# Recurrent, attention and feed-forward layers with product-key expert retrieval

A Trainium2 kernel in raw Bass, and a series of changes to it. Each change is traced through the code, then its result is given.

The sync engine streams weights by DMA into the four-slot ring `wring` and the two-slot buffer `fw`, and the tensor engine multiplies them into the PSUM tensors `ps_a` to `ps_d`. The scalar engine applies activations and copies out of PSUM, the vector engine does norms, gating and the expert dot products and sums, and gpsimd gathers expert rows into the eight-slot ring `rows` through the two halves of `idx_now`. Each engine keeps a `Lane` of `Counter` objects, whose `const` plus loop-register terms, less `back`, give the value that their waits ask for. `Lane.loop` asserts that every counter advances by what the loop declares. Opening raises of `chunk_done`, `gate_done`, `up_done`, `down_done` and `row_used` stand for ring slots that are free at the start.

## The inputs

The reference program's inputs, by name, type and shape:

~~~text
x: float32 [1, 256, 1024]
mem: float32 [1, 256, 1024]
ffn1_gate: float32 [2, 1024, 2816]
ffn1_up: float32 [2, 1024, 2816]
ffn1_down: float32 [2, 2816, 1024]
w_in: float32 [2, 1024, 3072]
conv_w: float32 [2, 3, 256]
rec_lb: float32 [2, 512]
rec_norm_g: float32 [2, 512]
pool_w: float32 [2, 4, 64, 64]
pool_scale: float32 [2, 256]
w_out: float32 [2, 1024, 1024]
ca_q: float32 [2, 1024, 1024]
ca_k: float32 [2, 1024, 1024]
ca_v: float32 [2, 1024, 1024]
ca_o: float32 [2, 1024, 1024]
ffn2_gate: float32 [2, 1024, 2816]
ffn2_up: float32 [2, 1024, 2816]
ffn2_down: float32 [2, 2816, 1024]
ln_g: float32 [2, 4, 1024]
ln_b: float32 [2, 4, 1024]
c_2: float32 [1, 1024]
ctx_2: float32 [1, 256, 1024]
c_ctx_2: float32 [1024]
ada_w_2: float32 [2, 1024, 6144]
ada_b_2: float32 [2, 6144]
norm1_gain_2: float32 [2, 1024]
norm2_gain_2: float32 [2, 1024]
w_qkv_2: float32 [2, 1024, 1536]
q_norm_gain_2: float32 [2, 128]
k_norm_gain_2: float32 [2, 128]
w_o_2: float32 [2, 1024, 1024]
attn_sinks_2: float32 [1, 8]
peer_w_q_2: float32 [2, 1024, 2048]
peer_sub_keys_2: float32 [2, 2, 128, 128]
peer_u_2: float32 [2, 16384, 1024]
peer_v_2: float32 [2, 16384, 1024]
~~~

## The kernel

This version passes the check below. Parts that the changes do not touch are left out, as marked.

~~~python
from contextlib import ExitStack, contextmanager
import numpy as np
import concourse.bass as bass
from concourse import mybir
F32 = mybir.dt.float32
BF16 = mybir.dt.bfloat16
U32 = mybir.dt.uint32
U8 = mybir.dt.uint8
ALU = mybir.AluOpType
ACT = mybir.ActivationFunctionType
AX = mybir.AxisListType.X
P = 128
D = 1024
KT = D // P
T = 256
NB = T // P
L = 2
FT = 2816 // P
ALPHA = (2.0 * L) ** 0.25
LN_EPS = 1e-5
RMS_EPS = 1e-6
CHUNK = 64
REC_H = 4
CA_H = 4
CA_SCALE = 256.0 ** -0.5
HEADS = 8
GROUPS = 2
REP = HEADS // GROUPS
SCALE = 128.0 ** -0.5
N_KEYS = 128
N_EXPERTS = N_KEYS * N_KEYS
PEER_H = 8
TOPK = 16
SLOTS = PEER_H * TOPK
LOWEST = -3.0e38
NEG = -1e30
WR = 4
MIX_CHUNKS = 64
ADA_CHUNKS, QKV_CHUNKS, WO_CHUNKS, PQ_CHUNKS = 48, 12, 8, 16
SECOND_CHUNKS = ADA_CHUNKS + QKV_CHUNKS + WO_CHUNKS + PQ_CHUNKS
GR = 8
FT_STEP = 4
FT_TURNS = (FT - 2) // FT_STEP
HEAD_SLOTS = GR
FT_SLOTS = (SLOTS - HEAD_SLOTS) // (FT_TURNS * FT_STEP)
TURN_SLOTS = FT_SLOTS * FT_STEP
assert HEAD_SLOTS + TURN_SLOTS * FT_TURNS == SLOTS and TURN_SLOTS % GR == 0
CONSTS = dict(ident=128, mean_d=128, rot=128, cos=256, sin=256, rcount=512, restart=256,
              iota=16)
FIRST = dict(ln_g=32, ln_b=32, conv_w=6, lb=4, omlb=4, norm_g=4, pool_scale=2, pool_w=256)
SECOND = dict(ada_b=L * 48, gain1=L * 8, gain2=L * 8, q_gain=L, k_gain=L, sinks=8, c=16)
def columns(parts):
    at, out = 0, {}
    for name, n in parts.items():
        out[name] = (at, n)
        at += n
    return out, at
class Counter:
    def __init__(self, lane, sem):
        self.lane, self.sem, self.const = lane, sem, 0
    def value(self, back=0):
        v = self.const - back
        for reg, per in self.lane.loops:
            if per.get(self):
                v = reg * per[self] + v
        return v
    def inc(self, ins, by=1):
        ins.then_inc(self.sem, by)
        self.const += by
        return ins
    def take(self, by=1, back=0):
        self.const += by
        self.lane.eng.wait_ge(self.sem, self.value(back))
    def wait(self, back=0):
        self.lane.eng.wait_ge(self.sem, self.value(back))
class Lane:
    def __init__(self, eng, sems):
        self.eng, self.sems, self.loops, self.made = eng, sems, [], {}
    def __getitem__(self, name):
        if name not in self.made:
            self.made[name] = Counter(self, self.sems[name])
        return self.made[name]
    @contextmanager
    def loop(self, n, **per):
        per = {self[name]: by for name, by in per.items()}
        begun = {c: c.const for c in self.made.values()}
        with self.eng.Fori(0, n) as reg:
            self.loops.append((reg, per))
            yield reg
            self.loops.pop()
        for c in self.made.values():
            moved = c.const - begun.get(c, 0)
            assert moved == per.get(c, 0), (c.sem, moved, per.get(c, 0))
            c.const += (n - 1) * moved
SEMS = """consts_in window_in vecs_in masks_in x_in mem_in ctx_in subk_in weights_0 weights_1 weights_2 weights_3 chunk_done
gate_in_0 gate_in_1 up_in_0 up_in_1 down_in_0 down_in_1 gate_done up_done down_done silu_done hidden_done
acc_done resid_done mean_done centred_done square_done var_done std_done scaled_done h_done layer_vecs lb_max lb_exp eps_set
z_done f_done log_done decay_done exp_done qk_done level_done level_taken o_done o_square_done o_ms_done o_std_done
pooled_sums pool_mm_done pooled_done conv_done rec_done
cs_done cmax_done cexp_done cprob_done cpt_done cpt_taken co_done co_taken
c_silu ada_done mods_done sq2_done ms2_done std2_done norm2_done mod2_done qkv_taken qk_sq_done qk_ms_done qk_std_done
qk_normed rot_done roped s_done s_taken s_max sink_exp s_exp s_prob pt_done pt_taken pv_done pv_taken wo_done x_added
tm_done tm_taken pq_taken sc_done sc_taken top_ready top_exp idx_done idx_now_done dots_done gelu_done
rows_0 rows_1 rows_2 rows_3 rows_4 rows_5 rows_6 rows_7 row_used pout_done po_tm_done x_final
zeros_set pool_pause dve_pause act_step dve_step pool_step stored""".split()
def program(nc, a, out):
    with ExitStack() as ctx:
        sems = {n: ctx.enter_context(nc.semaphore(n)) for n in SEMS}
        def sb(name, cols, dt=F32):
            return ctx.enter_context(nc.sbuf_tensor(name, [P, cols], dt))
        def view(tile, at, *dims):
            n = int(np.prod(dims))
            names = [f"d{i}" for i in range(len(dims))]
            if len(dims) == 1:
                return tile[:, at:at + n]
            return tile[:, at:at + n].rearrange(f"p ({' '.join(names)}) -> p {' '.join(names)}",
                                                **dict(zip(names[1:], dims[1:])))
        x_t = view(sb("x_t", KT * T), 0, KT, T)
        mem_tile = sb("mem_t", KT * T)
# ... lines 120 to 122 left out
        h_tm = view(sb("h_tm", NB * D), 0, NB, D)
        rows = view(sb("rows", GR * D), 0, GR, D)
        fw = view(sb("fw", 2 * 3 * D), 0, 2, 3, D)
        wring = view(sb("wring", WR * D), 0, WR, D)
        keys_t = view(sb("keys_t", GROUPS * 2 * T), 0, GROUPS, 2 * T)
        vals_tile = sb("vals", 4 * T)
# ... lines 129 to 141 left out
        idx = view(sb("idx", NB * SLOTS, U32), 0, NB, SLOTS)
        idx_now = view(sb("idx_now", 2 * GR, U32), 0, 2, GR)
        gates = view(sb("gates", NB * SLOTS), 0, NB, SLOTS)
        dots = sb("dots", SLOTS)
# ... lines 146 to 154 left out
        def const(name, *dims):
            at, n = cc[name]
            return view(consts, at, *(dims or (n,)))
# ... lines 158 to 160 left out
        def vec(tile, where, name, i=0, n=1):
            at = where[name][0] + i
            return tile[:, at:at + n]
# ... lines 164 to 198 left out
        cand = view(arena, 8192, PEER_H, TOPK, TOPK)
        onehot = [view(arena, 10240 + 2048 * i, PEER_H, TOPK, TOPK) for i in range(2)]
        cand2 = view(arena, 14336, PEER_H, TOPK * TOPK)
        pscore2 = view(arena, 16384, 2 * PEER_H, N_KEYS)
        top_v = view(arena, 18432, 2 * PEER_H, TOPK)
        top_iu = arena[:, 18688:18944].bitcast(U32).rearrange("p (j k) -> p j k", k=TOPK)
        pos_u = arena[:, 3200:3584].bitcast(U32)
        ps_a = ctx.enter_context(nc.psum_tensor("ps_a", [P, 2048], F32))
        ps_b = ctx.enter_context(nc.psum_tensor("ps_b", [P, 1024], F32))
        ps_c = ctx.enter_context(nc.psum_tensor("ps_c", [P, 512], F32))
        ps_d = ctx.enter_context(nc.psum_tensor("ps_d", [P, 512], F32))
        acc_t = view(ps_a, 0, KT, T)
        block = ctx.enter_context(nc.Block())
        @block.sync
        def _(eng):
            sp = Lane(eng, sems)
            for name, tile, n in (("consts", consts, n_consts), ("vecs2", second, n_second)):
                eng.dma_start(tile[:, :], a[name]).then_inc(sems["consts_in" if name == "consts" else "vecs_in"], 16)
            eng.dma_start(ctx_t, a["ctx_t"]).then_inc(sems["ctx_in"], 16)
            eng.dma_start(subk, a["subk"]).then_inc(sems["subk_in"], 16)
            eng.dma_start(first[:, :], a["vecs1"]).then_inc(sems["vecs_in"], 16)
            eng.dma_start(masks_in[:, :], a["masks"]).then_inc(sems["masks_in"], 16)
            eng.dma_start(x_t, a["x_t"]).then_inc(sems["x_in"], 16)
            eng.dma_start(mem_t, a["mem_t"]).then_inc(sems["mem_in"], 16)
            def chunk_loads(src, at, n):
                def load(s, row):
                    sp["chunk_done"].take()
                    sp[f"weights_{s}"].inc(eng.dma_start(wring[:, s, :], row), 16)
                turns = n // WR
                per = {f"weights_{s}": 16 for s in range(WR)}
                if turns > 2:
                    with sp.loop(turns, chunk_done=WR, **per) as i:
                        for s in range(WR):
                            load(s, src[bass.ds(i * WR + (at + s), 1), :, :].rearrange("a p c -> (a p) c"))
                else:
                    for j in range(n):
                        load(j % WR, src[bass.ds(at + j, 1), :, :].rearrange("a p c -> (a p) c"))
            def ff_loads(tile, ft, part):
                sp[("gate_done", "up_done", "down_done")[part]].take()
                sp[f"{('gate', 'up', 'down')[part]}_in_{ft % 2}"].inc(eng.dma_start(
                    fw[:, ft % 2, part, :], a["ffn"][bass.ds(tile, 1), part, :, :].rearrange("a p c -> (a p) c")), 16)
            chunk_loads(a["second_w"], 0, SECOND_CHUNKS)
            chunk_loads(a["second_w"], SECOND_CHUNKS, ADA_CHUNKS)
            ff_per = {f"{n}_in_{s}": 16 for n in ("gate", "up", "down") for s in range(2)}
            ff_turn = {k: 16 * FT_STEP // 2 for k in ff_per} | dict(gate_done=FT_STEP, up_done=FT_STEP,
                                                                    down_done=FT_STEP)
            ff_layer = {k: 16 * FT for k in ff_per} | dict(gate_done=2 * FT, up_done=2 * FT, down_done=2 * FT)
            with sp.loop(L, chunk_done=MIX_CHUNKS, **{f"weights_{s}": 16 * MIX_CHUNKS // WR for s in range(WR)},
                         **ff_layer) as l:
                for w in range(2):
                    for ft in range(2):
                        for part in range(3):
                            ff_loads(l * (2 * FT) + (w * FT + ft), ft, part)
                    if w == 0:
                        chunk_loads(a["mix_w"], l * MIX_CHUNKS, WR)
                    else:
                        chunk_loads(a["mix_w"], l * MIX_CHUNKS + (MIX_CHUNKS - WR), WR)
                    with sp.loop(FT_TURNS, **ff_turn) as i:
                        for ft in range(FT_STEP):
                            for part in range(3):
                                ff_loads(l * (2 * FT) + (w * FT + 2 + ft) + i * FT_STEP, ft, part)
                    if w == 0:
                        chunk_loads(a["mix_w"], l * MIX_CHUNKS + WR, MIX_CHUNKS - 2 * WR)
            chunk_loads(a["second_w"], ADA_CHUNKS, SECOND_CHUNKS - ADA_CHUNKS)
            chunk_loads(a["second_w"], SECOND_CHUNKS + ADA_CHUNKS + 8, 4)
            sp["chunk_done"].wait()
            eng.dma_start(window, a["window"]).then_inc(sems["window_in"], 16)
            chunk_loads(a["second_w"], SECOND_CHUNKS + ADA_CHUNKS, SECOND_CHUNKS - ADA_CHUNKS)
            sp["x_final"].take(3)
            eng.dma_start(out, x_t).then_inc(sems["stored"], 16)
            eng.wait_ge(sems["stored"], 16)
        @block.gpsimd
        def _(eng):
            po = Lane(eng, sems)
            G = nc.gpsimd
            def pause():
                eng.sem_inc(sems["pool_pause"], 1)
            def gather(table, where, base=None):
                per = {f"rows_{s}": 32 for s in range(GR)}
                with po.loop(SLOTS // (2 * GR), row_used=2 * GR, idx_now_done=2, **per) as i:
                    for half in range(2):
                        po["row_used"].wait()
                        po["idx_now_done"].inc(G.tensor_copy(
                            idx_now[:, half, :], where[:, bass.ds(i * (2 * GR) + half * GR, GR)]))
                        po["idx_now_done"].wait()
                        for s in range(GR):
                            po["row_used"].take()
                            pause()
                            po[f"rows_{s}"].inc(G.indirect_dma_start(
                                rows[:, s, :], None, table,
                                bass.IndirectOffsetOnAxis(ap=idx_now[:, half, s:s + 1], axis=0)), 16)
            def pooling():
                def step(ins):
                    po["pool_step"].inc(ins)
                    po["pool_step"].wait()
                po["z_done"].take(10)
                s0, s1 = pool_s
                src, n = pool_u, 1
                for g, dst in enumerate((s0, s1, s0, s1)):
                    step(G.tensor_tensor(dst[:, :, 2 * n - 1:], src[:, :, 2 * n - 1:],
                                         src[:, :, n - 1:T + 16 - n], ALU.add))
                    t, half = g // 2, slice(64 * (g % 2), 64 * (g % 2) + 64)
                    step(G.tensor_tensor(pool_p[half, t, :], dst[half, t, 16:], rcount[half, t, :], ALU.mult))
                    last = G.tensor_tensor(pool_p[half, t, :], pool_p[half, t, :], pool_u[half, t, 16:], ALU.subtract)
                    if g < 3:
                        step(last)
                    src, n = dst, 2 * n
                po["pooled_sums"].inc(last)
                po["pooled_sums"].wait()
                pause()
                po["z_done"].const += 14
            slots = dict(row_used=2 * SLOTS, idx_now_done=4 * SLOTS // (2 * GR),
                         **{f"rows_{s}": 64 * SLOTS // (2 * GR) for s in range(GR)})
            po["idx_done"].take(2)
            with po.loop(L, z_done=24, pooled_sums=1, pool_step=11, **slots) as l:
                where = idx[:, bass.ds(l, 1), :].rearrange("p a s -> p (a s)")
                gather(a["peer_u"], where)
                pooling()
                gather(a["peer_v"], where)
            with po.loop(L, idx_done=2, **{k: 2 * v for k, v in slots.items()}):
                po["idx_done"].take(2)
                pause()
                for b in range(NB):
                    gather(a["peer_u"], idx[:, b, :])
                    gather(a["peer_v"], idx[:, b, :])
        @block.tensor
        def _(eng):
            pe = Lane(eng, sems)
            mm = nc.tensor.matmul
            def chunk(s):
                pe[f"weights_{s}"].take(16)
                return wring[:, s, :]
            def acc_groups(src, act_ready=None):
                for j in range(KT):
                    w = chunk(j % WR)
                    for k in range(KT):
                        if j == 0 and act_ready:
                            act_ready(k)
                        ins = mm(acc_t[:, j, :], w[:, k * P:(k + 1) * P], src[:, k, :], start=k == 0, stop=k == KT - 1)
                    pe["chunk_done"].inc(ins)
            def fm_group(c, bank, src, act_ready=None):
                for t in range(2):
                    w = chunk((c + t) % WR)
                    for k in range(KT):
                        if t == 0 and act_ready:
                            act_ready(k)
                        ins = mm(bank[:, t * T:(t + 1) * T], w[:, k * P:(k + 1) * P], src[:, k, :],
                                 start=k == 0, stop=k == KT - 1)
                    pe["chunk_done"].inc(ins)
            def tm_group(c, bank, src):
                w = [chunk((c + t) % WR) for t in range(2)]
                for b in range(NB):
                    for k in range(KT):
                        ins = mm(bank[:, b * T:(b + 1) * T], src[:, k, b * P:(b + 1) * P],
                                 w[k // 4][:, (k % 4) * T:(k % 4 + 1) * T], start=k == 0, stop=k == KT - 1)
                        if b == NB - 1 and k in (3, 7):
                            pe["chunk_done"].inc(ins)
            def mean_of(src, bank, weights, ready, n_ready):
                for k in range(KT):
                    if k % (KT // n_ready) == 0:
                        ready.take()
                    ins = mm(bank, weights, src[:, k, :], start=k == 0, stop=k == KT - 1)
                return ins
            def ada(l):
                with pe.loop(ADA_CHUNKS // WR, chunk_done=WR, **{f"weights_{s}": 16 for s in range(WR)}) as i:
                    for s in range(WR):
                        w = chunk(s)
                        for k in range(KT):
                            ins = mm(ps_d[:, bass.ds(i * (2 * WR) + 2 * s, 2)], w[:, k * P:(k + 1) * P],
                                     cond[:, 2 * k:2 * k + 2], start=k == 0, stop=k == KT - 1)
                        pe["chunk_done"].inc(ins)
            def rms():
                pe["ms2_done"].inc(mean_of(sq2, ps_c[:, 0:T], mean_d, pe["sq2_done"], 4))
            def mod_ready(k):
                pe["mod2_done"].take()
# ... lines 374 to 387 left out
            def qk_stats(banks):
                for j, bank in banks:
                    pe["qk_sq_done"].take()
                    ins = mm(bank, mean_d, view(arena, 9216 + 512 * j, 512), start=True, stop=True)
                pe["qk_ms_done"].inc(ins)
            qk_banks = [(j, ps_a[:, j * 512:(j + 1) * 512]) for j in range(4)] + [(4, ps_d[:, :])]
            def rotate():
                pe["qk_normed"].take()
                for j, bank in qk_banks:
                    ins = mm(bank, rot, view(arena, 6656 + 512 * j, 512), start=True, stop=True)
                pe["rot_done"].inc(ins)
# ... lines 399 to 401 left out
                def unit_scores(u):
                    b, g = u // GROUPS, u % GROUPS
                    if u:
                        pe["s_taken"].take()
                    for r in range(REP):
                        ins = mm(ps_a[:, r * 512:r * 512 + n], qk_n[:, REP * g + r, b * P:(b + 1) * P],
                                 keys_t[:, g, 0:n], start=True, stop=True)
                    pe["s_done"].inc(ins)
# ... lines 410 to 431 left out
            def project_out():
                acc_groups(o_t)
# ... lines 434 to 447 left out
                pe["tm_taken"].take()
                for b in range(NB):
                    if b:
                        pe["sc_taken"].take()
                    for j in range(2 * PEER_H):
                        ins = mm(ps_a[:, j * N_KEYS:(j + 1) * N_KEYS], pq_t[:, j, b * P:(b + 1) * P],
                                 subk[:, l, j % 2, :], start=True, stop=True)
                    pe["sc_done"].inc(ins)
                pe["sc_taken"].take()
            def finish():
                pe["pout_done"].take(NB)
                for k in range(KT):
                    for b in range(NB):
                        ins = nc.tensor.transpose(acc_t[:, k, b * P:(b + 1) * P], h_tm[:, b, k * P:(k + 1) * P], ident)
                pe["po_tm_done"].inc(ins)
            eng.sem_inc(sems["chunk_done"], WR)
            for n in ("gate_done", "up_done", "down_done"):
                eng.sem_inc(sems[n], 2)
            eng.wait_ge(sems["consts_in"], 16)
            eng.wait_ge(sems["subk_in"], 16)
            pe["c_silu"].take()
            ada(0)
            rms()
            qkv(True)
            qk_stats(qk_banks)
            attention([0, 1])
            project_out()
            peer_scores(0)
            ada(1)
            eng.wait_ge(sems["x_in"], 16)
            eng.wait_ge(sems["mem_in"], 16)
            eng.wait_ge(sems["zeros_set"], 1)
            def feed_forward(h_ready):
# ... lines 481 to 483 left out
                def gate_up(ft, first=False):
                    bank = ps_b[:, (ft % 2) * 512:(ft % 2 + 1) * 512]
                    for part, name in enumerate(("gate", "up")):
                        pe[f"{name}_in_{ft % 2}"].take(16)
                        for k in range(KT):
                            if first and part == 0:
                                h_ready(k)
                            ins = mm(bank[:, part * T:(part + 1) * T], fw[:, ft % 2, part, k * P:(k + 1) * P],
                                     x_t[:, k, :], start=k == 0, stop=k == KT - 1)
                        pe[f"{name}_done"].inc(ins)
                def down(ft, last=False):
                    pe["hidden_done"].take()
                    pe[f"down_in_{ft % 2}"].take(16)
                    for j in range(KT):
                        ins = mm(acc_t[:, j, :], fw[:, ft % 2, 2, j * P:(j + 1) * P], hidden[:, ft % 2, :],
                                 start=False, stop=last, skip_group_check=True)
                        if j == KT - 1:
                            pe["down_done"].inc(ins)
                gate_up(0, True)
                per = {f"{n}_in_{s}": 16 * FT_STEP // 2 for n in ("gate", "up", "down") for s in range(2)}
                with pe.loop(FT_TURNS, hidden_done=FT_STEP, gate_done=FT_STEP, up_done=FT_STEP, down_done=FT_STEP,
                             **per):
                    for q in range(FT_STEP):
# ... lines 507 to 511 left out
            def layer_norm():
                pe["mean_done"].inc(mean_of(resid, ps_c[:, 0:T], mean_d, pe["resid_done"], 4))
                pe["var_done"].inc(mean_of(sq, ps_d[:, 0:T], mean_d, pe["square_done"], 4))
            def h_take(k):
                pe["h_done"].take()
            def h_have(k):
                if k == 0:
                    pe["h_done"].wait()
            ff = {f"{n}_in_{s}": 16 * FT for n in ("gate", "up", "down") for s in range(2)}
            with pe.loop(L, chunk_done=MIX_CHUNKS, **{f"weights_{s}": 16 * MIX_CHUNKS // WR for s in range(WR)},
# ... lines 522 to 528 left out
                def group(g, c, src, ready=None, tm=False):
                    if g:
                        pe["z_done"].wait(1)
                    bank = ps_b[:, (g % 2) * 512:(g % 2 + 1) * 512]
                    if tm:
                        tm_group(c, bank, src)
                    else:
                        fm_group(c, bank, src, ready)
                    pe["z_done"].const += 1
# ... lines 538 to 555 left out
                pe["level_taken"].take(2)
                pe["z_done"].wait(0)
                for h in range(REC_H):
                    o = ps_a[:, 1024 + h * T:1024 + (h + 1) * T]
# ... lines 560 to 582 left out
                for g in range(20, 24):
                    group(g, 2 * g, x_t, h_take if g == 20 else None)
                pe["z_done"].wait(0)
                def ca_scores(b):
                    for h in range(CA_H):
                        for c in range(2):
                            ins = mm(ps_a[:, b * 1024 + h * T:b * 1024 + (h + 1) * T],
                                     ca_q[:, 2 * h + c, b * P:(b + 1) * P], ca_k[:, 2 * h + c, :],
                                     start=c == 0, stop=c == 1)
                    pe["cs_done"].inc(ins)
# ... lines 593 to 615 left out
                layer_norm()
                pe["h_done"].const += KT
            finish()
            for l in range(L):
                rms()
                qkv(True)
                qk_stats(qk_banks)
                rotate()
                attention([0, 1, 2, 3])
                project_out()
                peer_scores(l)
                if l == 0:
                    rms()
                    qkv(False)
                    qk_stats(qk_banks[4:])
                    pe["roped"].take()
                finish()
        @block.scalar
        def _(eng):
            ac = Lane(eng, sems)
            ac["chunk_done"].const = WR
            ac["up_done"].const = 2
            def act(out, in_, func, **k):
                return nc.scalar.activation(out, in_, func, **k)
            def rms(src, l, part, who):
                for j in range(4):
                    ac["sq2_done"].inc(act(sq2[:, 2 * j:2 * j + 2, :], src[:, 2 * j:2 * j + 2, :], ACT.Square))
                ac["ms2_done"].take()
                ac["std2_done"].inc(act(std[:, :], ps_c[:, 0:T], ACT.Sqrt, bias=eps[:, 1:2]))
                for k in range(KT):
                    if k % 2 == 0:
                        ac["norm2_done"].take()
                    ac["mod2_done"].inc(act(h2[:, k, :], h2[:, k, :], ACT.Identity, scale=gains[:, l, part, k, who:who + 1],
                                            bias=mods[:, l, 24 * part + k, who:who + 1]))
            def qkv(full, first_block):
                for g in (range(5) if full else [4]):
                    bank = ps_b[:, (g % 2) * 512:(g % 2 + 1) * 512]
                    ac["chunk_done"].take(2)
# ... lines 654 to 692 left out
                    ac["pq_taken"].inc(act(pq_t[:, 2 * g:2 * g + 2, :],
                                           ps_b[:, (g % 2) * 512:(g % 2 + 1) * 512], ACT.Copy))
                for b in range(NB):
                    ac["sc_done"].take()
                    if b:
                        ac["idx_done"].take()
                    for j in range(4):
                        ins = act(pscore[:, 4 * j:4 * j + 4, :], ps_a[:, j * 512:(j + 1) * 512], ACT.Copy)
                    ac["sc_taken"].inc(ins)
                    ac["top_ready"].take()
                    ac["top_exp"].inc(act(top_sc[:, :, :], top_sc[:, :, :], ACT.Exp))
                ac["idx_done"].const += 1
            def peer_gelu():
                ac["dots_done"].take()
                ac["gelu_done"].inc(act(wts[:, :], dots[:, :], ACT.Gelu_apprx_tanh))
            eng.wait_ge(sems["vecs_in"], 32)
            at = sc_["c"][0]
            ac["c_silu"].inc(act(cond[:, :], second[:, at:at + 2 * KT], ACT.Silu))
            ac["lb_max"].take()
            ac["lb_exp"].inc(act(lbs[:, 8:16], lbs[:, 0:8], ACT.Exp))
            ac["chunk_done"].const += ADA_CHUNKS
            eng.wait_ge(sems["ctx_in"], 16)
            ac["eps_set"].take()
            rms(ctx_t, 0, 0, 1)
            qkv(True, 0)
            attention([0, 1], False)
            peer_scores(ctx_t, 0, 1)
            ac["chunk_done"].const += ADA_CHUNKS
            def feed_forward():
                def tile(ft):
                    ac["up_done"].take()
                    ac["silu_done"].inc(act(silu[:, ft % 2, :], ps_b[:, (ft % 2) * 512:(ft % 2) * 512 + T], ACT.Silu))
                tile(0)
                with ac.loop(FT_TURNS, up_done=FT_STEP, silu_done=FT_STEP, hidden_done=FT_STEP):
                    for q in range(FT_STEP):
                        ac["hidden_done"].wait()
                        tile(q + 1)
                        ac["hidden_done"].const += 1
                ac["hidden_done"].wait()
                tile(FT - 1)
                ac["hidden_done"].const += 2
            def layer_norm(n):
                for j in range(4):
                    ac["centred_done"].take()
                    ac["square_done"].inc(act(sq[:, 2 * j:2 * j + 2, :], resid[:, 2 * j:2 * j + 2, :], ACT.Square))
                ac["var_done"].take()
                ac["std_done"].inc(act(std[:, :], ps_d[:, 0:T], ACT.Sqrt, bias=eps[:, 0:1]))
                for k in range(KT):
                    if k % 2 == 0:
                        ac["scaled_done"].take()
                    ac["h_done"].inc(act(x_t[:, k, :], resid[:, k, :], ACT.Identity, scale=vec(cur, fc, "ln_g", n * KT + k),
                                         bias=vec(cur, fc, "ln_b", n * KT + k)))
            with ac.loop(L, chunk_done=MIX_CHUNKS, up_done=2 * FT, silu_done=2 * FT, hidden_done=2 * FT,
                         centred_done=16, square_done=16, var_done=4, std_done=4, scaled_done=16, h_done=4 * KT,
                         z_done=24, f_done=1, log_done=1, decay_done=8, exp_done=8, o_done=1, o_square_done=2,
                         o_ms_done=1, o_std_done=1, pool_mm_done=1, pooled_done=1, cmax_done=NB, cexp_done=NB,
                         cpt_done=2 * NB, cpt_taken=2 * NB, co_done=NB, co_taken=NB, dots_done=1, gelu_done=1,
# ... lines 750 to 753 left out
                def group(g, dst, func=ACT.Copy):
                    ac["chunk_done"].take(2)
                    ac["z_done"].inc(act(dst, ps_b[:, (g % 2) * 512:(g % 2 + 1) * 512], func))
                def exps(i):
                    ac["decay_done"].take()
                    ac["exp_done"].inc(act(dec[i % 2], dec[i % 2], ACT.Exp))
# ... lines 760 to 817 left out
                layer_norm(3)
            for l in range(L):
                ac["x_final"].take()
                ac["h_done"].wait()
                rms(x_t, l, 0, 0)
                qkv(True, 2)
                attention([0, 1, 2, 3], l == 1)
                peer_scores(x_t, l, 0)
                if l == 0:
                    rms(ctx_t, 1, 0, 1)
                    qkv(False, 0)
                for b in range(NB):
                    peer_gelu()
        @block.vector
        def _(eng):
            ve = Lane(eng, sems)
            ve["chunk_done"].const = WR
            ve["up_done"].const = 2
            ve["row_used"].const = GR
            V = nc.vector
            phase = [0]
            def done(ins):
                return ve["dve_step"].inc(ins)
            def settle():
                ve["dve_step"].wait()
            def bcast(ap, *shape):
                return ap.to_broadcast([P, *shape])
            def modulation(l):
                ve["chunk_done"].take(ADA_CHUNKS)
                at = sc_["ada_b"][0] + 48 * l
                done(V.tensor_tensor(mods[:, l], ps_d[:, 0:96].rearrange("p (j w) -> p j w", w=2),
                                     bcast(second[:, at:at + 48].unsqueeze(2), 48, 2), ALU.add))
                settle()
                for part in range(2):
# ... lines 852 to 858 left out
            def rms(src):
                ve["std2_done"].take()
                done(V.reciprocal(std[:, :], std[:, :]))
                settle()
                for j in range(4):
                    ve["norm2_done"].inc(V.tensor_tensor(h2[:, 2 * j:2 * j + 2, :], src[:, 2 * j:2 * j + 2, :],
                                                         bcast(std[:, :].unsqueeze(1), 2, T), ALU.mult))
            def qk_norm(l, first_tile, rope, key_at):
                n = 10 - first_tile
                ve["qk_std_done"].take()
                ve["qkv_taken"].take(6 if n == 10 else 2)
                done(V.reciprocal(qk_r[:, first_tile:10, :], qk_r[:, first_tile:10, :]))
                settle()
                gq, gk = (second[:, sc_[g][0] + l:sc_[g][0] + l + 1] for g in ("q_gain", "k_gain"))
                k_out = qk_n[:, 8:10, :] if rope else keys_t[:, :, key_at:key_at + T]
                last = V.scalar_tensor_tensor(k_out, qk_raw[:, 8:10, :], gk, qk_r[:, 8:10, :], ALU.mult, ALU.mult)
                if n == 10:
# ... lines 876 to 928 left out
            def gated_add(x, ps, l, part, who, sig):
                for k in range(KT):
                    ins = V.scalar_tensor_tensor(x[:, k, :], ps[:, k, :], mods[:, l, 24 * part + 16 + k, who:who + 1],
                                                 x[:, k, :], ALU.mult, ALU.add)
                    if sig == "x_added":
                        ve[sig].inc(ins)
                    elif k < KT - 1:
                        done(ins)
                    else:
                        settle()
                        ve[sig].inc(ins)
            def top_experts(l, b):
                J, H = range(2 * PEER_H), range(PEER_H)
                ve["sc_taken"].take()
                def best(values, left, top, at, js):
                    for j in js:
                        done(V.max(top[:, j, 0:8], values[:, j, :]))
# ... lines 946 to 1001 left out
            def dot_slot(s, h, out):
                ve[f"rows_{s}"].take(16)
                ve["row_used"].wait(1)
                ve["row_used"].inc(V.scalar_tensor_tensor(acc2[s % 2], rows[:, s, :], 1.0, h, ALU.mult, ALU.mult, accum_out=out))
            def sum_slot(s, w, first=False):
                ve[f"rows_{s}"].take(16)
                if first:
                    ins = V.tensor_scalar(acc2[s % 2], rows[:, s, :], w, None, ALU.mult)
                else:
                    ve["row_used"].wait(1)
                    ins = V.scalar_tensor_tensor(acc2[s % 2], rows[:, s, :], w, acc2[s % 2], ALU.mult, ALU.add)
                ve["row_used"].inc(ins)
            def head_slots(summing, h):
                for s in range(HEAD_SLOTS):
                    if summing:
                        sum_slot(s, wts[:, s:s + 1], s < 2)
                    else:
                        dot_slot(s, h, dots[:, s:s + 1])
            def turn_begin(summing, i):
                settle()
                if summing:
                    ve["row_used"].wait()
                    done(V.tensor_copy(stage[:, :], wts[:, bass.ds(i * TURN_SLOTS + HEAD_SLOTS, TURN_SLOTS)]))
                    settle()
            def turn_slots(summing, h, at, n):
                for q in range(at, at + n):
                    if summing:
                        sum_slot(q % GR, stage[:, q:q + 1])
                    else:
                        dot_slot(q % GR, h, stage[:, q:q + 1])
            def turn_end(summing, i):
                if not summing:
                    ve["row_used"].wait()
                    done(V.tensor_copy(dots[:, bass.ds(i * TURN_SLOTS + HEAD_SLOTS, TURN_SLOTS)], stage[:, :]))
            def phase_end(summing, out):
                ve["row_used"].wait()
                if summing:
                    ve["pout_done"].inc(V.tensor_tensor(out, acc2[0], acc2[1], ALU.add))
                    ve["pout_done"].wait()
                else:
                    settle()
                    ve["dots_done"].inc(V.tensor_copy(dots[:, 0:1], dots[:, 0:1]))
            def weigh(gate):
                ve["gelu_done"].take()
                done(V.tensor_tensor(wts[:, :], wts[:, :], gate, ALU.mult))
                settle()
            per_turn = dict(row_used=TURN_SLOTS, dve_step=1, **{f"rows_{s}": 16 * TURN_SLOTS // GR for s in range(GR)})
            def peer(b):
                for summing in (False, True):
                    head_slots(summing, h_tm[:, b, :])
                    with ve.loop(FT_TURNS, **per_turn) as i:
                        turn_begin(summing, i)
                        turn_slots(summing, h_tm[:, b, :], 0, TURN_SLOTS)
                        turn_end(summing, i)
                    phase_end(summing, h_tm[:, b, :])
                    if not summing:
                        weigh(gates[:, b, :])
            ve["zeros_set"].inc(V.memset(zeros[:, :], 0.0))
            done(V.memset(eps[:, 0:1], LN_EPS))
            settle()
            ve["eps_set"].inc(V.memset(eps[:, 1:2], RMS_EPS))
            eng.sem_inc(sems["row_used"], GR)
            eng.wait_ge(sems["vecs_in"], 32)
            eng.wait_ge(sems["consts_in"], 16)
            raw = [vec(first, fc, "lb", l * n_first, 4) for l in range(L)]
            done(V.tensor_tensor(lbs[:, 24:28], raw[0], raw[1], ALU.max))
            settle()
            done(V.tensor_tensor(lbs[:, 0:4], raw[0], lbs[:, 24:28], ALU.subtract))
            settle()
            ve["lb_max"].inc(V.tensor_tensor(lbs[:, 4:8], raw[1], lbs[:, 24:28], ALU.subtract))
            ve["lb_exp"].take()
            done(V.tensor_tensor(lbs[:, 16:20], lbs[:, 8:12], lbs[:, 12:16], ALU.add))
            settle()
            done(V.reciprocal(lbs[:, 20:24], lbs[:, 16:20]))
            settle()
            for l in range(L):
                done(V.tensor_tensor(lbs[:, 4 * l:4 * l + 4], lbs[:, 8 + 4 * l:12 + 4 * l], lbs[:, 20:24], ALU.mult))
# ... lines 1079 to 1092 left out
            def project_out(x, l, who):
                for j in range(4):
                    ve["chunk_done"].take(2)
                gated_add(x, acc_t, l, 0, who, "x_added")
# ... lines 1097 to 1113 left out
            def feed_forward(l, summing):
                h = h_tm[:, bass.ds(l, 1), :].rearrange("p a d -> p (a d)")
                def tile(ft):
                    ve["up_done"].take()
                    ve["silu_done"].take()
                    ve["down_done"].take()
                    ve["hidden_done"].inc(V.scalar_tensor_tensor(
                        hidden[:, ft % 2, :], ps_b[:, (ft % 2) * 512 + T:(ft % 2 + 1) * 512], 0.5, silu[:, ft % 2, :],
                        ALU.mult, ALU.mult))
# ... lines 1123 to 1132 left out
                phase_end(summing, h)
                ve["down_done"].wait(-2)
            def layer_norm(wait=0):
                for j in range(4):
# ... lines 1137 to 1156 left out
            with ve.loop(L, chunk_done=MIX_CHUNKS, up_done=2 * FT, silu_done=2 * FT, down_done=2 * FT, hidden_done=2 * FT,
# ... lines 1158 to 1161 left out
                         dve_step=DVE_STEPS, **all_slots) as l:
                ve["h_done"].wait()
                ve["layer_vecs"].inc(V.tensor_copy(cur[:, :], first[:, bass.ds(l * n_first, n_first)]))
                feed_forward(l, False)
# ... lines 1166 to 1286 left out
            gated_add(ctx_t, acc_t, 0, 1, 1, "x_final")
            ve["h_done"].wait()
            for l in range(L):
                if l == 1:
# ... lines 1291 to 1313 left out
DVE_STEPS = 66
# ... lines 1315 to 1343 left out
    def fm(v):
        return np.moveaxis(v.reshape(*v.shape[:-1], -1, P), -1, 0)
    def fm_chunks(w):
        return w.reshape(KT, P, -1, P).transpose(2, 1, 0, 3).reshape(-1, P, D)
    def tm_chunks(w):
        return w.reshape(2, 4, P, -1, T).transpose(3, 0, 2, 1, 4).reshape(-1, P, D)
    def act(v):
        return v.T.reshape(KT, P, T).transpose(1, 0, 2)
# ... lines 1352 to 1383 left out
def kernel(**inputs):
# ... lines 1385 to 1388 left out
    for name, v in laid_out({n: np.asarray(v) for n, v in inputs.items()}).items():
        v = np.ascontiguousarray(v)
        arrays[f"in_{name}"] = v
        args[name] = nc.dram_tensor(f"in_{name}", v.shape, mybir.dt.from_np(v.dtype), kind="ExternalInput").ap()
    out = nc.dram_tensor("out_x", (P, KT, T), F32, kind="ExternalOutput").ap()
# ... lines 1394 to 1398 left out
~~~

## The check

Each version is built for the chip and then run in the instruction-level simulator with its race detector on. The run must end, and the outputs must be finite and agree with the reference within bounds. A version can fail by a data race (a PSUM bank conflict among them), a semaphore race, a deadlock, NaN or inf, wrong values, a read of memory that it has not written, or a refusal by the build. The simulator fills memory that was never written with NaN and refuses most reads of bytes that still belong to an earlier tile.

## Change 1, to the kernel above

This one passes the check and is taken as given; a later change starts from it.

~~~diff
--- before.py
+++ after.py
@@ -73,9 +73,10 @@
         self.lane.eng.wait_ge(self.sem, self.value(back))
     def wait(self, back=0):
         self.lane.eng.wait_ge(self.sem, self.value(back))
+AHEAD = dict(chunk_done=WR, gate_done=2, up_done=2, down_done=2, row_used=GR, h_done=1, z_done=1, hidden_done=1)
 class Lane:
-    def __init__(self, eng, sems):
-        self.eng, self.sems, self.loops, self.made = eng, sems, [], {}
+    def __init__(self, eng, sems, refills=()):
+        self.eng, self.sems, self.loops, self.made, self.refills = eng, sems, [], {}, refills
     def __getitem__(self, name):
         if name not in self.made:
             self.made[name] = Counter(self, self.sems[name])
~~~

## Change 2, on top of change 1

~~~diff
--- before.py
+++ after.py
@@ -80,17 +80,19 @@
     def __getitem__(self, name):
         if name not in self.made:
             self.made[name] = Counter(self, self.sems[name])
+            self.made[name].const = 0 if name in self.refills else AHEAD.get(name, 0)
         return self.made[name]
     @contextmanager
     def loop(self, n, **per):
         per = {self[name]: by for name, by in per.items()}
         begun = {c: c.const for c in self.made.values()}
+        begin = {name: 0 if name in self.refills else AHEAD.get(name, 0) for name in self.sems}
         with self.eng.Fori(0, n) as reg:
             self.loops.append((reg, per))
             yield reg
             self.loops.pop()
-        for c in self.made.values():
-            moved = c.const - begun.get(c, 0)
+        for name, c in self.made.items():
+            moved = c.const - begun.get(c, begin[name])
             assert moved == per.get(c, 0), (c.sem, moved, per.get(c, 0))
             c.const += (n - 1) * moved
 SEMS = """consts_in window_in vecs_in masks_in x_in mem_in ctx_in subk_in weights_0 weights_1 weights_2 weights_3 chunk_done
@@ -212,7 +214,7 @@
         block = ctx.enter_context(nc.Block())
         @block.sync
         def _(eng):
-            sp = Lane(eng, sems)
+            sp = Lane(eng, sems, ("chunk_done", "gate_done", "up_done", "down_done"))
             for name, tile, n in (("consts", consts, n_consts), ("vecs2", second, n_second)):
                 eng.dma_start(tile[:, :], a[name]).then_inc(sems["consts_in" if name == "consts" else "vecs_in"], 16)
             eng.dma_start(ctx_t, a["ctx_t"]).then_inc(sems["ctx_in"], 16)
@@ -270,7 +272,7 @@
             eng.wait_ge(sems["stored"], 16)
         @block.gpsimd
         def _(eng):
-            po = Lane(eng, sems)
+            po = Lane(eng, sems, ("row_used",))
             G = nc.gpsimd
             def pause():
                 eng.sem_inc(sems["pool_pause"], 1)
@@ -278,7 +280,7 @@
                 per = {f"rows_{s}": 32 for s in range(GR)}
                 with po.loop(SLOTS // (2 * GR), row_used=2 * GR, idx_now_done=2, **per) as i:
                     for half in range(2):
-                        po["row_used"].wait()
+                        po["row_used"].wait(-1)
                         po["idx_now_done"].inc(G.tensor_copy(
                             idx_now[:, half, :], where[:, bass.ds(i * (2 * GR) + half * GR, GR)]))
                         po["idx_now_done"].wait()
@@ -461,9 +463,8 @@
                     for b in range(NB):
                         ins = nc.tensor.transpose(acc_t[:, k, b * P:(b + 1) * P], h_tm[:, b, k * P:(k + 1) * P], ident)
                 pe["po_tm_done"].inc(ins)
-            eng.sem_inc(sems["chunk_done"], WR)
-            for n in ("gate_done", "up_done", "down_done"):
-                eng.sem_inc(sems[n], 2)
+            for n in ("chunk_done", "gate_done", "up_done", "down_done"):
+                eng.sem_inc(sems[n], AHEAD[n])
             eng.wait_ge(sems["consts_in"], 16)
             eng.wait_ge(sems["subk_in"], 16)
             pe["c_silu"].take()
@@ -634,8 +635,6 @@
         @block.scalar
         def _(eng):
             ac = Lane(eng, sems)
-            ac["chunk_done"].const = WR
-            ac["up_done"].const = 2
             def act(out, in_, func, **k):
                 return nc.scalar.activation(out, in_, func, **k)
             def rms(src, l, part, who):
@@ -706,6 +705,8 @@
             def peer_gelu():
                 ac["dots_done"].take()
                 ac["gelu_done"].inc(act(wts[:, :], dots[:, :], ACT.Gelu_apprx_tanh))
+            for n in ("h_done", "z_done"):
+                eng.sem_inc(sems[n], AHEAD[n])
             eng.wait_ge(sems["vecs_in"], 32)
             at = sc_["c"][0]
             ac["c_silu"].inc(act(cond[:, :], second[:, at:at + 2 * KT], ACT.Silu))
@@ -831,10 +832,7 @@
                     peer_gelu()
         @block.vector
         def _(eng):
-            ve = Lane(eng, sems)
-            ve["chunk_done"].const = WR
-            ve["up_done"].const = 2
-            ve["row_used"].const = GR
+            ve = Lane(eng, sems, ("down_done",))
             V = nc.vector
             phase = [0]
             def done(ins):
@@ -1061,7 +1059,8 @@
             done(V.memset(eps[:, 0:1], LN_EPS))
             settle()
             ve["eps_set"].inc(V.memset(eps[:, 1:2], RMS_EPS))
-            eng.sem_inc(sems["row_used"], GR)
+            for n in ("row_used", "hidden_done"):
+                eng.sem_inc(sems[n], AHEAD[n])
             eng.wait_ge(sems["vecs_in"], 32)
             eng.wait_ge(sems["consts_in"], 16)
             raw = [vec(first, fc, "lb", l * n_first, 4) for l in range(L)]
~~~

The change starts each `Counter` at its `AHEAD` value unless `refills` names it, adds matching raises of `h_done`, `z_done` and `hidden_done`, and has `gather` wait with `-1`. Two things are to be checked: whether every lane's starting `const` fits the amount its semaphore is raised by, and whether `row_used.wait(-1)` can always be met and protects the half of `idx_now` being overwritten.

`refills` names counters that go on counting from 0: four on `sp`, `row_used` on `po`, `down_done` on `ve`. `ac` and `ve` still begin `chunk_done` at 4 and `up_done` at 2, and `ve` begins `row_used` at 8. `h_done`, `z_done` and `hidden_done` gain one in the semaphore and one in each counter, so their waits stand for the same work. On `pe` the four counters now equal that engine's own raises, and its printed lines only `inc` them. `begin` measures a counter made inside a loop from that same start, so `moved` is its true advance.

Before batch m of eight gathers `po["row_used"]` is 8m, so `wait(-1)` asks 8m + 1, exactly what the next `take()` asks. Only the `idx_now` copy is newly held back by it, and in the printed lines gpsimd alone waits on `idx_now_done`, so no circle arises. Less the raise of 8, that is 8m - 7 rows used. Batch m - 2, the half's last reader, ends at row 8m - 8, and each use follows `ve[f"rows_{s}"].take(16)`. The Trainium skill's page "DMA: Bandwidth & Descriptors" says the full 16 means the data landed.

Verdict: it passes the check.

Result: the version passed the check.

## Change 3, on top of change 2

~~~diff
--- before.py
+++ after.py
@@ -280,7 +280,7 @@
                 per = {f"rows_{s}": 32 for s in range(GR)}
                 with po.loop(SLOTS // (2 * GR), row_used=2 * GR, idx_now_done=2, **per) as i:
                     for half in range(2):
-                        po["row_used"].wait(-1)
+                        po["row_used"].wait()
                         po["idx_now_done"].inc(G.tensor_copy(
                             idx_now[:, half, :], where[:, bass.ds(i * (2 * GR) + half * GR, GR)]))
                         po["idx_now_done"].wait()
@@ -463,8 +463,9 @@
                     for b in range(NB):
                         ins = nc.tensor.transpose(acc_t[:, k, b * P:(b + 1) * P], h_tm[:, b, k * P:(k + 1) * P], ident)
                 pe["po_tm_done"].inc(ins)
-            for n in ("chunk_done", "gate_done", "up_done", "down_done"):
-                eng.sem_inc(sems[n], AHEAD[n])
+            eng.sem_inc(sems["chunk_done"], WR)
+            for n in ("gate_done", "up_done", "down_done"):
+                eng.sem_inc(sems[n], 2)
             eng.wait_ge(sems["consts_in"], 16)
             eng.wait_ge(sems["subk_in"], 16)
             pe["c_silu"].take()
~~~

The change turns `row_used.wait(-1)` in `gather` into `row_used.wait()`, and writes the tensor engine's opening raises with `WR` and 2 instead of `AHEAD[n]`. Two things are to be checked: whether `row_used.wait()` ensures that the earlier gathers reading that half of `idx_now` have finished before `tensor_copy` overwrites it, and whether the four semaphores are raised by the amounts their waiting lanes count from.

`half` alternates, so batch m of eight gathers overwrites the part of `idx_now` that batch m - 2 read. `po["row_used"]` starts at 0 and stands at 8m before batch m, so `wait()` asks 8m. Eight of that is the opening raise, which leaves 8m - 8 rows used by the vector engine, and the last gather of batch m - 2 is row 8m - 8. The vector engine uses a row only after `ve[f"rows_{s}"].take(16)`. The Trainium skill's page "DMA: Bandwidth & Descriptors" states that the full 16 means all data has landed, so those gathers no longer need their indices. Batches 0 and 1 ask 0 and 8 and have no earlier reader. The `rows` slots stay guarded by `take()`, which asks 8m + 1 before the first refill.

`WR` is 4 and is what `AHEAD["chunk_done"]` holds; the other three entries are 2. The raises are thus 4, 2, 2 and 2, at the same point of the tensor program. `sp` counts from 0 and gets four ring slots and two `fw` slots free, while `ac` and `ve` begin `chunk_done` at 4 and `up_done` at 2. `ve["chunk_done"].take(ADA_CHUNKS)` first asks 52, which is 4 plus all 48 chunks.

Verdict: it passes the check.

Result: the version passed the check.

## Change 4, on top of change 2

~~~diff
--- before.py
+++ after.py
@@ -272,7 +272,7 @@
             eng.wait_ge(sems["stored"], 16)
         @block.gpsimd
         def _(eng):
-            po = Lane(eng, sems, ("row_used",))
+            po = Lane(eng, sems)
             G = nc.gpsimd
             def pause():
                 eng.sem_inc(sems["pool_pause"], 1)
~~~

The change builds the gpsimd lane without `refills`, so its `row_used` counter takes its starting `const` from `AHEAD`. Two things are to be checked: whether the first `row_used` waits in `gather` can be met by the vector engine's opening raise before any row has been gathered, and whether `moved` for `row_used` still equals its `per` in every `po.loop`.

The vector engine's opening raise puts `row_used` at 8, and every later raise comes from a row it has used. `po["row_used"]` now starts at 8 as well, so the first `po["row_used"].wait(-1)` in `gather` asks for 9. The ninth raise belongs to the first `dot_slot`, with s = 0. Its `ve["row_used"].wait(1)` asks 7 and would be met, but `ve[f"rows_{s}"].take(16)` needs `rows_0` at 16. Only `G.indirect_dma_start` into slot 0 raises `rows_0`, and in the gpsimd program it stands behind the wait for 9. Gpsimd waits for the vector engine and the vector engine for gpsimd.

The other engines stop in turn. `hidden_done` is raised by the vector engine, so `down` on the tensor engine and `ac["hidden_done"].wait()` run out, and with `down` halted the sync engine gets no more `down_done`.

`row_used` is declared in each `po.loop` and made before `begun`, so the start of 8 cancels. A `gather` pass moves 16 against `2 * GR`, and the layer loop moves 256 against `2 * SLOTS`. The assertion holds, and the program stops when run.

Verdict: it deadlocks.

Result: the version deadlocked.

~~~text
DeadlockException: Deadlock detected!
simulate(): machine quiescent with 5 timeline(s) still parked — deadlock:
  Core 0: DVE waits for PL, PL waits for DVE.
  The program has branches, so an instruction said to be still to come may never run.
  Core 0: DVE is stuck at I-10448 (FusedRegOps, just before kernel.py:1004): rows_0 (Sem200) is 0 and must be >= 16. PL I-745 (DMACopy, kernel.py:290) would add 16, but comes 5 instructions after I-10270, where PL is stuck; 11 more instructions would add to it.
  Core 0: PL is stuck at I-10270 (FusedRegOps, just before kernel.py:284): row_used (Sem208) is 8 and must be >= 9. DVE I-6797 (TensorScalarPtr, kernel.py:1004) would add 1, but comes 2 instructions after I-10448, where DVE is stuck; 319 more instructions would add to it.
[cut]
~~~
